# A change to a kernel

A Trainium2 kernel in Tile for eight cores. Each change is traced through the code before it is run; then its result is given, and at the end why.

## The inputs

From the reference program:

~~~python
D_MODEL = 1024
BATCH = 1
SEQ = 2048
DEPTH = 1
N_MIXERS = 2
EPS = 1e-6
ATT_Q_HEADS = 16
ATT_KV_HEADS = 4
ATT_GROUP = ATT_Q_HEADS // ATT_KV_HEADS
ATT_HEAD_DIM = 64
WINDOW = 128
ATT_BLOCK = 128
REL_BUCKETS = 32
REL_MAX_DIST = 128
RET_HEADS = 4
RET_QK_DIM = D_MODEL // RET_HEADS
RET_V_DIM = 2 * RET_QK_DIM
RET_CHUNK = 128
ROPE_BASE = 10000.0
FFN_HIDDEN = -(-8 * D_MODEL // (3 * 256)) * 256
kernel_name = 'hybrid_swa_sink_retention_encoder'
_drawn_inputs = setup_float32
def setup_float32(seed: int = 0) -> dict:
    key = jax.random.key(0)
    ks = jax.random.split(key, 20)
    D = D_MODEL
    n_att = (DEPTH + N_MIXERS - 1) // N_MIXERS
    n_ret = DEPTH // N_MIXERS
    f32 = jnp.float32
    def w(k, shape, fan_in, scale=1.0):
        return jax.random.normal(k, shape, f32) * (scale * fan_in ** -0.5)
    att_qkv_w = (ATT_Q_HEADS + 2 * ATT_KV_HEADS) * ATT_HEAD_DIM
    ret_in_w = 2 * RET_HEADS * RET_QK_DIM + 2 * RET_HEADS * RET_V_DIM
    gam = 1.0 - np.exp(np.linspace(math.log(1 / 32), math.log(1 / 512), RET_HEADS))
    base_logit = jnp.asarray(np.log(gam / (1.0 - gam)), f32)
    return {
        'x': jax.random.normal(ks[0], (BATCH, SEQ, D), f32),
        'c': jax.random.normal(ks[1], (BATCH, D), f32),
        'rel_bias': jax.random.normal(ks[2], (REL_BUCKETS, ATT_Q_HEADS), f32) * 0.5,
        'att_w_qkv': w(ks[3], (n_att, D, att_qkv_w), D),
        'att_w_o': w(ks[4], (n_att, ATT_Q_HEADS * ATT_HEAD_DIM, D), ATT_Q_HEADS * ATT_HEAD_DIM),
        'att_sink': jax.random.normal(ks[5], (n_att, ATT_Q_HEADS), f32),
        'ret_w_in': w(ks[6], (n_ret, D, ret_in_w), D),
        'ret_w_o': w(ks[7], (n_ret, RET_HEADS * RET_V_DIM, D), RET_HEADS * RET_V_DIM),
        'ret_decay_fwd': base_logit[None] + 0.1 * jax.random.normal(ks[8], (n_ret, RET_HEADS), f32),
        'ret_decay_bwd': base_logit[None] + 0.1 * jax.random.normal(ks[9], (n_ret, RET_HEADS), f32),
        'ada_w': w(ks[10], (DEPTH, D, 6 * D), D, 0.5),
        'ada_b': 0.02 * jax.random.normal(ks[11], (DEPTH, 6 * D), f32),
        'mix_norm_pre': 1.0 + 0.05 * jax.random.normal(ks[12], (DEPTH, D), f32),
        'mix_norm_post': 1.0 + 0.05 * jax.random.normal(ks[13], (DEPTH, D), f32),
        'ffn_norm_pre': 1.0 + 0.05 * jax.random.normal(ks[14], (DEPTH, D), f32),
        'ffn_norm_post': 1.0 + 0.05 * jax.random.normal(ks[15], (DEPTH, D), f32),
        'ffn_w_in': w(ks[16], (DEPTH, D, 2 * FFN_HIDDEN), D),
        'ffn_w_out': w(ks[17], (DEPTH, FFN_HIDDEN, D), FFN_HIDDEN),
    }
def setup_float32(seed=0):
    import zlib
    import numpy as np
    out = dict(_drawn_inputs(seed))
    spreads = {}
    factors = {'att_sink': 8.0,
     'mix_norm_pre': 4.959,
     'mix_norm_post': 3.444,
     'ffn_norm_pre': 3.089,
     'ffn_norm_post': 4.093}
    for name, (base, spread) in spreads.items():
        noise = np.random.default_rng([zlib.crc32(name.encode()), seed]).standard_normal(out[name].shape)
        drawn = base * np.exp(spread * noise) if base else spread * noise
        out[name] = __import__('jax').numpy.asarray(drawn.astype(out[name].dtype))
    for name, factor in factors.items():
        out[name] = (out[name] * factor).astype(out[name].dtype)
    return out
def setup_inputs():
    return {k: jnp.asarray(v).astype(jnp.bfloat16) for k, v in setup_float32(0).items()}
~~~

## The kernel

This version passes the check below.

~~~python
import math
from contextlib import ExitStack
import ml_dtypes
import numpy as np
import concourse.bass as bass
from concourse import mybir
from concourse.libnrt import (
    PhysicalAddress,
    get_dma_mask_from_physical,
    logical_to_physical_core_id,
)
from concourse.libnrt import TRN2_NUM_CORES_PER_NODE as NODE
F32 = mybir.dt.float32
BF16 = mybir.dt.bfloat16
F16 = mybir.dt.float16
ALU = mybir.AluOpType
ACTF = mybir.ActivationFunctionType
GROUPS = [list(range(8))]
NEG = -1e30
def input_shard_spec():
    return {}
def _chip(arm):
    me = arm.logical % 8
    return me, [logical_to_physical_core_id(arm.logical - me + r, arm.node_id_4, trn_type="TRN2") for r in range(8)]
def _engines(mask):
    return bin(mask).count("1")
def _bucket_table():
    t = np.zeros((33, 512), np.float32)
    for r in range(512):
        rel = r - 255
        n = abs(rel)
        nb, max_exact = 16, 8
        nf = np.float32(max(n, 1))
        large = max_exact + int(
            np.float32(np.log(nf / np.float32(max_exact))) / np.float32(math.log(128 / max_exact)) * np.float32(nb - max_exact)
        )
        large = min(large, nb - 1)
        t[(nb if rel > 0 else 0) + (n if n < max_exact else large), r] = 1.0
        if n > 128:
            t[32, r] = NEG
    return t
def kernel(tc, ins, outs):
    nc = tc.nc
    x = ins["x"][0]
    out = outs[0][0]
    wqkv = ins["att_w_qkv"][0]
    wo = ins["att_w_o"][0]
    adaw = ins["ada_w"][0]
    win = ins["ffn_w_in"][0]
    wout = ins["ffn_w_out"][0]
    onehot_d = nc.inline_tensor(_bucket_table().astype(ml_dtypes.bfloat16), name="bucket_onehot")
    edge = np.zeros((8, 2), np.float32)
    edge[0, 0] = 8 * NEG
    edge[7, 1] = 8 * NEG
    edge_d = nc.inline_tensor(edge, name="edge_mask")
    ident_d = nc.inline_tensor(np.eye(128, dtype=np.float32), name="ident128")
    ones_d = nc.inline_tensor(np.ones((4, 512), ml_dtypes.bfloat16), name="ones")
    pid = nc.partition_id()
    with ExitStack() as es:
        const = es.enter_context(tc.sbuf_pool(name="const", bufs=1))
        wpool = es.enter_context(tc.sbuf_pool(name="wts", bufs=13))
        act = es.enter_context(tc.sbuf_pool(name="act", bufs=1))
        work = es.enter_context(tc.sbuf_pool(name="work", bufs=2))
        dram = es.enter_context(tc.tile_pool(name="dram", bufs=1, space=bass.MemoryType.DRAM))
        psS = es.enter_context(tc.psum_pool(name="psS", bufs=3))
        psT = es.enter_context(tc.psum_pool(name="psT", bufs=2))
        psG = es.enter_context(tc.psum_pool(name="psG", bufs=3))
        E = mybir.EngineType
        order = es.enter_context(ExitStack())
        order.enter_context(tc.manual_schedule(engines={E.PE, E.DVE, E.Activation, E.Pool, E.SP}))
        def b2k(name, dt=BF16):
            return work.tile([128, 1024], dt, name=name, tag="b2k", bufs=3)
        def wtile(name):
            return wpool.tile([128, 4096], BF16, name=name, tag="w")
        aw1 = wtile("aw1")[:, 0:2048].rearrange("p (j n) -> p j n", j=8)
        nc.sync.dma_start(
            out=aw1, in_=adaw[:, bass.ds(pid * 256, 256)].rearrange("(p j) n -> p j n", j=8)
        )
        c_sb = const.tile([128, 8], BF16, name="c_sb")
        nc.scalar.dma_start(out=c_sb[:], in_=ins["c"][0].rearrange("(p j) -> p j", j=8))
        qT = act.tile([128, 4, 2, 2, 256], F16, name="qT")
        rb = const.tile([33, 16], BF16, name="rb")
        nc.vector.memset(rb[32:33, :], 1.0)
        zero = work.tile([128, 384], BF16, name="pts", bufs=3)
        nc.vector.memset(zero[:], 0.0)
        nc.scalar.dma_start(out=rb[0:32, :], in_=ins["rel_bias"][:, :])
        oh = const.tile([33, 512], BF16, name="oh")
        nc.scalar.dma_start(out=oh[:], in_=onehot_d[:, :])
        ident_f = const.tile([128, 128], F32, name="ident_f")
        nc.scalar.dma_start(out=ident_f[:], in_=ident_d[:, :])
        nc.vector.memset(qT[64:128, :, 0, :, :], 0.0)
        nc.vector.memset(qT[0:64, :, 1, :, :], 0.0)
        ab1 = const.tile([1, 256], BF16, name="ab1")
        nc.sync.dma_start(out=ab1[:], in_=ins["ada_b"][0:1, bass.ds(pid * 256, 256)])
        xs = act.tile([128, 2, 1024], BF16, name="xs")
        nc.sync.dma_start(
            out=xs[:], in_=x[bass.ds(pid * 256, 256), :].rearrange("(t p) d -> p t d", p=128)
        )
        wkv = wtile("wkv")
        wkv_v = wkv[:].rearrange("p (k n) -> p k n", k=8)
        nc.sync.dma_start(
            out=wkv_v[:, :, 0:256], in_=wqkv[:, 1024:1280].rearrange("(k p) n -> p k n", p=128)
        )
        nrow = const.tile([16, 128], BF16, name="nrow")
        nc.scalar.dma_start(out=nrow[0:8, :], in_=ins["mix_norm_pre"][0].rearrange("(k p) -> k p", p=128))
        nc.scalar.dma_start(out=nrow[8:16, :], in_=ins["ffn_norm_pre"][0].rearrange("(k p) -> k p", p=128))
        nrd = dram.tile([8, 512], BF16, name="nrd")
        nc.gpsimd.dma_start(out=nrd[0:2, :], in_=ins["mix_norm_post"][0].rearrange("(r n) -> r n", r=2))
        nc.gpsimd.dma_start(out=nrd[2:6, :], in_=ones_d[:, :])
        nc.gpsimd.dma_start(out=nrd[6:8, :], in_=ins["ffn_norm_post"][0].rearrange("(r n) -> r n", r=2))
        one = const.tile([1, 1], F16, name="one")
        nc.vector.memset(one[:], 1.0)
        def keep_warm(n):
            w = psS.tile([128, 384], F32, name="warm", tag="s")
            for _ in range(n):
                nc.tensor.matmul(w[:, 0:256], zero[:, 0:128], zero[:, 0:256], start=True, stop=True)
        mhalf = const.tile([128, 1], F32, name="mhalf")
        nc.vector.memset(mhalf[:], -0.5)
        rx_v, xsum = [], []
        def rstd_of(ssq, name):
            r = work.tile([128, 1], F32, name=name, tag="rstd", bufs=8)
            v = const.tile([128, 1], F32, name=name + "v")
            xsum.append(v)
            nc.vector.tensor_scalar(v[:], ssq, 1024 * 1e-6, None, ALU.add)
            rx_v.append(nc.gpsimd.tensor_tensor(r[:], v[:], mhalf[:], ALU.pow))
            return r
        bvs = const.tile([128, 2, 4, 8], BF16, name="bvs")
        bvd = dram.tile([2, 512, 8], BF16, name="bvd")
        keep_warm(7)
        bvp = psG.tile([128, 4, 16], F32, name="bvp", tag="g")
        for j in range(4):
            nc.tensor.matmul(bvp[:, j, :], oh[:, j * 128 : (j + 1) * 128], rb[:], start=True, stop=True)
        nc.vector.tensor_scalar(bvs[:].rearrange("p t j h -> p j t h"), bvp[:].rearrange("p j (t h) -> p j t h", t=2), 8.0, None, ALU.mult)
        keep_warm(13)
        nc.scalar.dma_start(out=bvd[:].rearrange("t (j p) h -> p t j h", p=128), in_=bvs[:])
        m1s = work.tile([1, 256], F32, name="m1s", tag="f2k", bufs=2)
        m1 = const.tile([8, 256], F32, name="m1")
        with tc.collective(replica_groups=GROUPS, shared_outs=[m1[:]], sems=1) as cc:
            edge_sb = const.tile([128, 2], F32, name="edge_sb")
            nc.gpsimd.dma_start(
                out=edge_sb[:], in_=edge_d[bass.ds(pid, 1), :].rearrange("o n -> (o n)").partition_broadcast(128)
            )
            sink_b = const.tile([128, 16], BF16, name="sink_b")
            nc.gpsimd.dma_start(out=sink_b[:], in_=ins["att_sink"][0].partition_broadcast(128))
            th = const.tile([128, 8], F32, name="th")
            nc.scalar.activation(th[:], c_sb[:], ACTF.Tanh, scale=0.5)
            cu = const.tile([128, 8], F32, name="cu")
            nc.vector.scalar_tensor_tensor(cu[:], th[:], 1.0, c_sb[:], ALU.add, ALU.mult)
            cact = const.tile([128, 8], F16, name="cact")
            nc.vector.tensor_scalar(cact[:], cu[:], 0.5, None, ALU.mult)
            ident16 = const.tile([128, 128], F16, name="ident16")
            m1p = psG.tile([128, 512], F32, name="m1p", tag="g")
            for j in range(8):
                nc.tensor.matmul(m1p[0:1, 0:256], cact[:, j : j + 1], aw1[:, j, :], start=j == 0, stop=False)
            nc.tensor.matmul(m1p[0:1, 0:256], one[:], ab1[:], start=False, stop=True)
            keep_warm(9)
            nc.vector.tensor_copy(ident16[:], ident_f[:])
            ssq = [work.tile([128, 1], F32, name="ssq", bufs=8) for _ in range(2)]
            nc.scalar.activation(b2k("junk")[:], xs[:, 0, :], ACTF.Square, accum_out=ssq[0][:])
            nc.vector.tensor_tensor_reduce(
                b2k("junk")[:], xs[:, 1, :], xs[:, 1, :], 1.0, 0.0, ALU.mult, ALU.add, ssq[1][:]
            )
            m1s_copy = nc.vector.tensor_copy(m1s[:], m1p[0:1, 0:256])
            rx = [rstd_of(ssq[t][:], f"rx{t}") for t in range(2)]
            (recv,) = cc.sems
            inc = cc.remote_dma_broadcast_einops(m1[:], m1s[:], remote_sem=recv, repeat="R p f -> S (R p) f")
            cc.wait_inc(recv, inc, acquire=[m1[:]])
        sync_dep = mybir.DependencyInfo(mybir.DependencyClass.Sync, mybir.DependencyReason.DATA)
        bulk = []
        after = []
        def load(out_, in_, mb):
            d = nc.sync.dma_start(out=out_, in_=in_)
            if after:
                tc.add_manual_dep(d.ins, after.pop().ins.name, sync_dep)
            depth = 0.0
            for prev, size in reversed(bulk):
                depth += size
                if depth >= 1.0:
                    tc.add_manual_dep(d.ins, prev.ins.name, sync_dep)
                    break
            bulk.append((d, mb))
        wq = [wtile(f"wq{i}")[:].rearrange("p (k c) -> p k c", k=8) for i in range(2)]
        def load_columns(dst, n, c0):
            load(dst[:, :, n * 256 : (n + 1) * 256], wqkv[:, c0 : c0 + 256].rearrange("(k p) n -> p k n", p=128), 0.5)
        bias = act.tile([128, 5, 2, 128, 8], BF16, name="bias")
        def load_bias(i, j0, t):
            toep = bass.AP(bvd[:].tensor, bvd[:].offset + (t * 512 + j0) * 8, [[8, 128], [1, 1024]])
            load(bias[:, i, t], toep.rearrange("p (k h) -> p k h", h=8), 0.25)
        aw2 = wtile("aw2")[:].rearrange("p (j n) -> p j n", j=8)
        def load_aw2(i):
            load(
                aw2[:, :, i * 256 : (i + 1) * 256],
                adaw[:, bass.ds(pid * 512 + 2048 + i * 256, 256)].rearrange("(p j) n -> p j n", j=8),
                0.5,
            )
        ab2 = const.tile([4, 128], BF16, name="ab2")
        nc.sync.dma_start(
            out=ab2[:], in_=ins["ada_b"][0:1, bass.ds(pid * 512 + 2048, 512)].rearrange("o (q n) -> (o q) n", q=4)
        )
        nr = const.tile([4, 128], BF16, name="nr")
        nc.sync.dma_start(out=nr[:], in_=nrd[bass.ds(pid, 1), :].rearrange("o (q n) -> (o q) n", q=4))
        load_aw2(0)
        after.append(rx_v[1])
        load_columns(wq[0], 0, 0)
        load_bias(3, 0, 0)
        load_columns(wkv_v, 1, 1280)
        load_bias(1, 256, 0)
        load_bias(2, 128, 0)
        hT = act.tile([128, 8, 256], F16, name="hT", tag="hg0")
        xns = []
        for t in range(2):
            xns.append(b2k("xn", F16))
            nc.vector.tensor_scalar(xns[t][:], xs[:, t, :], rx[t][:], 32.0, ALU.mult, ALU.mult)
        ident = const.tile([128, 128], BF16, name="ident")
        nc.vector.tensor_copy(ident[:], ident_f[:])
        for t in range(2):
            tp = psT.tile([128, 8, 128], F16, name="tp", tag="t")
            for k in range(8):
                nc.tensor.transpose(tp[:, k, :], xns[t][:, k * 128 : (k + 1) * 128], ident16[:])
            dst = hT[:, :, (1 - t) * 128 : (2 - t) * 128]
            if t == 0:
                nc.vector.tensor_copy(dst, tp[:])
            else:
                nc.scalar.copy(dst, tp[:])
        nps = psG.tile([128, 16], BF16, name="nps", tag="g")
        nc.tensor.transpose(nps[:], nrow[:], ident[0:16, 0:16])
        ncol = const.tile([128, 16], F32, name="ncol")
        nc.vector.tensor_copy(ncol[:], nps[:])
        m2c = const.tile([128, 4], F32, name="m2c")
        def ada2_half(i):
            m2p = psG.tile([128, 2], F32, name="m2p", tag="g")
            for q in range(2):
                c0 = i * 256 + q * 128
                for j in range(8):
                    nc.tensor.matmul(
                        m2p[:, q : q + 1], aw2[:, j, c0 : c0 + 128], cact[:, j : j + 1], start=j == 0, stop=j == 7
                    )
            yield
            nc.scalar.copy(m2c[:, 2 * i : 2 * i + 2], m2p[:])
            yield
        t1 = psG.tile([128, 2, 8], F32, name="t1", tag="g")
        for h in range(2):
            nc.tensor.transpose(t1[:, h, :], m1[:, h * 128 : (h + 1) * 128], ident_f[0:8, 0:8])
        m2g0 = ada2_half(0)
        next(m2g0)
        keep_warm(8)
        sh1 = const.tile([128, 8], F32, name="sh1")
        a1 = const.tile([128, 8], F32, name="a1")
        nc.vector.tensor_copy(sh1[:].rearrange("p (r h) -> p r h", h=2), t1[:, :, 0:4].rearrange("p h r -> p r h"))
        nc.vector.scalar_tensor_tensor(
            a1[:].rearrange("p (r h) -> p r h", h=2),
            t1[:, :, 4:8].rearrange("p h r -> p r h"),
            1.0,
            ncol[:, 0:8].rearrange("p (r h) -> p r h", h=2),
            ALU.add,
            ALU.mult,
        )
        for k in range(8):
            if k in (2, 5):
                nc.scalar.activation(
                    hT[:, k, :], hT[:, k, :], ACTF.Identity, bias=sh1[:, k : k + 1], scale=a1[:, k : k + 1]
                )
            else:
                nc.vector.tensor_scalar(
                    hT[:, k, :], hT[:, k, :], a1[:, k : k + 1], sh1[:, k : k + 1], ALU.mult, ALU.add
                )
        flip = const.tile([128, 128], BF16, name="flip")
        nc.vector.tensor_copy(flip[:], ident_f[:, ::-1])
        nsink = const.tile([128, 16], F32, name="nsink")
        nc.vector.tensor_scalar(nsink[:], sink_b[:], -1.0, None, ALU.mult)
        kT = act.tile([128, 4, 4, 128], F16, name="kT")
        vv = act.tile([128, 4, 256], F16, name="vv")
        psk = [psS.tile([128, 384], F32, name="psk", tag="s") for _ in range(2)]
        for k in range(8):
            for pr in range(2):
                nc.tensor.matmul(
                    psk[pr][:, 0:256],
                    wkv_v[:, k, pr * 128 : (pr + 1) * 128],
                    hT[:, k, :],
                    start=k == 0,
                    stop=k == 7,
                )
        for n in range(2):
            for half in (slice(0, 64), slice(64, 128)):
                for pr in range(2):
                    src = psk[pr][n * 64 : n * 64 + 64, 0:256].rearrange("p (u c) -> p u c", u=2)
                    dst = kT[half, 1:3, pr * 2 + n, :]
                    k_copy = nc.scalar.copy(dst, src) if pr else nc.vector.tensor_copy(dst, src)
        after.append(k_copy)
        for _ in m2g0:
            pass
        def q_proj(n):
            ps = psG.tile([128, 2, 256], F32, name="psq", tag="g")
            w = wq[n // 2]
            for u in range(2):
                c0 = (n % 2) * 256 + u * 128
                for k in range(8):
                    nc.tensor.matmul(ps[:, u, :], w[:, k, c0 : c0 + 128], hT[:, k, :], start=k == 0, stop=k == 7)
                    if k % 4 == 3 and (u, k) != (1, 7):
                        yield
            nc.vector.tensor_copy(qT[0:64, n, 0, :, :], ps[0:64, :, ::-1])
            nc.scalar.copy(qT[64:128, n, 1, :, :], ps[64:128, :, ::-1])
            yield
        for _ in q_proj(0):
            pass
        nc.vector.tensor_scalar(bias[:, 0, 0], bias[:, 3, 0], edge_sb[:, 0:1], None, ALU.add)
        for u in range(2):
            ps = psG.tile([128, 256], F32, name="psv", tag="g")
            for k in range(8):
                nc.tensor.matmul(
                    ps[:],
                    hT[:, k, u * 128 : (u + 1) * 128],
                    wkv_v[:, k, 256:512],
                    start=k == 0,
                    stop=k == 7,
                )
            nc.scalar.copy(vv[:, 1 + u, :], ps[:])
        load_columns(wq[0], 1, 256)
        load_columns(wq[1], 0, 512)
        for i, j0 in ((3, 0), (1, 256), (2, 128)):
            load_bias(i, j0, 1)
        load_columns(wq[1], 1, 768)
        load_aw2(1)
        wot = []
        for i in range(2):
            t = wtile(f"wo{i}")
            for k in range(2):
                r0 = i * 512 + k * 256
                load(
                    t[:, k * 2048 : (k + 1) * 2048].rearrange("p (k n) -> p k n", k=2),
                    wo[r0 : r0 + 256, :].rearrange("(k p) n -> p k n", p=128),
                    0.5,
                )
            wot.append(t)
        with tc.collective(
            replica_groups=GROUPS,
            shared_outs=[t[:, d] for t in (kT, vv) for d in (0, 3)],
            sems=4,
            alternate_barrier_sems=True,
        ) as cc:
            for t, i0 in ((kT, 0), (vv, 2)):
                for arm in tc.SwitchCoreId([mybir.EngineType.Pool], n=512):
                    me, phys = _chip(arm)
                    prev, here, nxt = phys[(me + 7) % 8], phys[me], phys[(me + 1) % 8]
                    for src, dst, to, i in ((1, 0, nxt, 0), (2, 3, prev, 1)):
                        pa = PhysicalAddress.from_phys(to)
                        cc.remote_dma(
                            t[:, dst],
                            t[:, src],
                            remote_sem=cc.sems[i0 + i],
                            pid=pa.pnc,
                            routing_id=pa.rid,
                            dma_engine_mask=get_dma_mask_from_physical(here, to),
                        )
                    for dst, frm, i in ((0, prev, 0), (3, nxt, 1)):
                        cc.wait_inc(
                            cc.sems[i0 + i], _engines(get_dma_mask_from_physical(frm, here)), acquire=[t[:, dst]]
                        )
        for i, j, e in ((0, 3, 0), (4, 1, 1)):
            nc.gpsimd.tensor_scalar(bias[:, i, 1], bias[:, j, 1], edge_sb[:, e : e + 1], None, ALU.add)
        nc.gpsimd.tensor_scalar(bias[:, 4, 0], bias[:, 1, 0], edge_sb[:, 1:2], None, ALU.add)
        wit, wut = [None] * 11, []
        def load_ffn():
            for f in range(11):
                t = wtile(f"wi{f}")
                v = t[:].rearrange("p (k s n) -> p k s n", k=8, s=2)
                for s in range(2):
                    c0 = s * 2816 + f * 256
                    load(v[:, :, s, :], win[:, c0 : c0 + 256].rearrange("(k p) n -> p k n", p=128), 0.5)
                wit[f] = t
            for i in range(6):
                n = 4 if i < 5 else 2
                t = wtile(f"wu{i}")
                for k in range(n // 2):
                    r0 = i * 512 + k * 256
                    load(
                        t[:, k * 2048 : (k + 1) * 2048].rearrange("p (k n) -> p k n", k=2),
                        wout[r0 : r0 + 256, :].rearrange("(k p) n -> p k n", p=128),
                        0.5,
                    )
                wut.append(t)
        m2s = const.tile([4, 128], F16, name="m2s")
        m2 = const.tile([32, 128], F16, name="m2")
        mods2 = const.tile([128, 16], F32, name="mods2")
        sh2, a2 = mods2[:, 0:8], mods2[:, 8:16]
        G = [act.tile([128, 1024], F32, name=f"G{i}") for i in range(2)]
        def ada2_send():
            yield from ada2_half(1)
            m2r = psG.tile([128, 128], F32, name="m2r", tag="g")
            nc.tensor.transpose(m2r[0:4, :], m2c[:], ident_f[:])
            yield
            m2b = work.tile([4, 128], F32, name="m2b", bufs=1)
            nc.vector.tensor_tensor(m2b[:], m2r[0:4, :], ab2[:], ALU.add)
            nc.vector.tensor_tensor(m2s[:], m2b[:], nr[:], ALU.mult)
            with tc.collective(replica_groups=GROUPS, shared_outs=[m2[:]], sems=1) as cc:
                (recv,) = cc.sems
                inc = cc.remote_dma_broadcast_einops(m2[:], m2s[:], remote_sem=recv, repeat="R p f -> S (R p) f")
                cc.wait_inc(recv, inc, acquire=[m2[:]])
            yield
        def ada2_use():
            for i, r in enumerate((0, 1, 6, 7)):
                ps = psG.tile([128, 512], F32, name="psg", tag="g")
                for q in range(4):
                    row = r * 4 + q
                    nc.tensor.matmul(
                        ps[:, q * 128 : q * 128 + 128],
                        ident16[0:32, row : row + 1].to_broadcast([32, 128]),
                        m2[:],
                        start=True,
                        stop=True,
                    )
                nc.scalar.mul(G[i // 2][:, (i % 2) * 512 : (i % 2) * 512 + 512], ps[:], 32.0)
                yield
        def ada2_columns():
            t2 = psG.tile([128, 32], F32, name="t2", tag="g")
            nc.tensor.matmul(t2[:], m2[:], ident16[0:32, 0:32], start=True, stop=True)
            nc.vector.tensor_copy(sh2, t2[:, 8:16])
            nc.vector.scalar_tensor_tensor(a2, t2[:, 16:24], 1.0, ncol[:, 8:16], ALU.add, ALU.mult)
        aT = [act.tile([128, 8, 128], BF16, name=f"aT{b}", tag=f"ah{b}") for b in range(2)]
        def attention(b):
            nmax = work.tile([128, 16], F32, name="nmax")
            ssum = work.tile([128, 16], F32, name="ssum")
            an = work.tile([128, 1024], BF16, name="an", bufs=2)[:].rearrange("p (h d) -> p h d", h=16)
            ps, ptss, pvs, ess = {}, {}, {}, {}
            def scores(i):
                h, n = i, i // 4
                s = psS.tile([128, 384], F32, name="s", tag="s")
                nc.tensor.matmul(
                    s[:].rearrange("p (j k) -> p j k", j=3),
                    qT[:, n, i % 2, i % 4 // 2, b * 128 : (b + 1) * 128],
                    kT[:, b : b + 3, n, :],
                    start=True,
                    stop=True,
                )
                nc.vector.tensor_tensor_reduce(
                    s[:].rearrange("p (j k) -> p j k", j=3),
                    s[:].rearrange("p (j k) -> p j k", j=3),
                    bias[:, 2 * b : 2 * b + 3, h // 8, :, h % 8],
                    -0.125,
                    nsink[:, h : h + 1],
                    ALU.add,
                    ALU.min,
                    nmax[:, h : h + 1],
                )
                p = work.tile([128, 384], BF16, name="p", bufs=5)
                nc.scalar.activation(
                    p[:], s[:], ACTF.Exp, bias=nmax[:, h : h + 1], scale=-1.0, accum_out=ssum[:, h : h + 1]
                )
                ps[i] = p
            def turn(i):
                p = ps.pop(i)
                pt = psT.tile([128, 3, 128], BF16, name="pt", tag="t")
                for j in range(3):
                    nc.tensor.transpose(pt[:, j, :], p[:, j * 128 : (j + 1) * 128], ident[:])
                pts = work.tile([128, 3, 128], BF16, name="pts", bufs=3)
                if i % 2 == 0:
                    nc.vector.tensor_copy(pts[:], pt[:])
                else:
                    nc.scalar.copy(pts[:], pt[:])
                ptss[i] = pts
            def sinks(pr):
                hs = slice(pr * 8, pr * 8 + 8)
                ess[pr] = work.tile([128, 8], F32, name="es")
                nc.vector.tensor_tensor(ess[pr][:], nmax[:, hs], nsink[:, hs], ALU.subtract)
                nc.scalar.activation(ess[pr][:], ess[pr][:], ACTF.Exp)
            def weigh(i):
                pr, d0 = i // 8, i // 4 * 64
                if i % 8 == 0:
                    pvs[pr] = psG.tile([128, 8, 64], F32, name="pv", tag="g")
                pts = ptss.pop(i)
                for j in range(3):
                    nc.tensor.matmul(
                        pvs[pr][:, i % 8, :],
                        pts[:, j, :],
                        vv[:, b + j, d0 : d0 + 64],
                        start=j == 0,
                        stop=j == 2,
                    )
                if i % 8 == 7:
                    hs = slice(pr * 8, pr * 8 + 8)
                    es_ = ess.pop(pr)
                    nc.vector.tensor_tensor(es_[:], es_[:], ssum[:, hs], ALU.add)
                    rin = work.tile([128, 8], F32, name="rin")
                    nc.vector.reciprocal(rin[:], es_[:])
                    nc.vector.tensor_tensor(
                        an[:, hs, :], pvs[pr][:], rin[:].unsqueeze(2).to_broadcast([128, 8, 64]), ALU.mult
                    )
            for i in range(16 + 6):
                if i < 16:
                    scores(i)
                if 0 <= i - 3 < 16:
                    turn(i - 3)
                if i in (9, 17):
                    sinks(i // 8 - 1)
                if 0 <= i - 5 < 16:
                    weigh(i - 5)
                if i in (17, 21):
                    pr = i // 4 - 4
                    at = psT.tile([128, 4, 128], BF16, name="at", tag="t")
                    for k in range(4):
                        h = pr * 8 + 2 * k
                        nc.tensor.transpose(at[:, k, :], an[:, h : h + 2, :].rearrange("p a d -> p (a d)"), flip[:])
                    dst = aT[b][:, pr * 4 : pr * 4 + 4, :]
                    if pr:
                        nc.vector.tensor_copy(dst, at[:])
                    else:
                        nc.scalar.copy(dst, at[:])
                yield
        def ssq_half(sq, ps, i):
            junk = b2k("junk")
            nc.scalar.activation(junk[:, 0:512], ps[:], ACTF.Square, accum_out=sq[:, i : i + 1])
        def rstd_of_halves(sq, name):
            r = work.tile([128, 1], F32, name=name, tag="rstd", bufs=8)
            v = work.tile([128, 1], F32, name=name + "v", tag="rstd", bufs=8)
            nc.vector.scalar_tensor_tensor(v[:], sq[:, 0:1], 1024 * 1e-6, sq[:, 1:2], ALU.add, ALU.add)
            nc.gpsimd.tensor_tensor(r[:], v[:], mhalf[:], ALU.pow)
            return r
        x2 = [act.tile([128, 1024], F32, name=f"x2_{b}") for b in range(2)]
        h2T, gT = [None, None], [None, None]
        def attn_out(b):
            sq = work.tile([128, 2], F32, name="sq", bufs=4)
            xy = work.tile([128, 2], F32, name="xy", bufs=2)
            yy = work.tile([128, 2], F32, name="yy", bufs=2)
            for i in range(2):
                ps = psG.tile([128, 512], F32, name="pso", tag="g")
                sl = slice(i * 512, (i + 1) * 512)
                for k in range(8):
                    wv = wot[k // 4][:].rearrange("p (k n) -> p k n", k=4)
                    nc.tensor.matmul(ps[:], aT[b][:, k, :], wv[:, k % 4, sl], start=k == 0, stop=k == 7)
                    if k in (1, 3, 5):
                        yield
                ssq_half(sq, ps, i)
                if i:
                    r = rstd_of_halves(sq, "ro")
                nc.vector.tensor_tensor(x2[b][:, sl], ps[:], G[0][:, sl], ALU.mult)
                junk = b2k("junk")
                nc.vector.tensor_tensor_reduce(
                    junk[:, 512:1024],
                    x2[b][:, sl],
                    xs[:, b, sl],
                    2.0,
                    xy[:, 0:1] if i else 0.0,
                    ALU.mult,
                    ALU.add,
                    xy[:, i : i + 1],
                )
                nc.scalar.activation(junk[:, 0:512], x2[b][:, sl], ACTF.Square, accum_out=yy[:, i : i + 1])
                yield
            v = work.tile([128, 1], F32, name="r2v", tag="rstd", bufs=8)
            r2 = work.tile([128, 1], F32, name="r2", tag="rstd", bufs=8)
            nc.vector.tensor_tensor(v[:], yy[:, 0:1], yy[:, 1:2], ALU.add)
            nc.vector.scalar_tensor_tensor(v[:], v[:], r[:], xy[:, 1:2], ALU.mult, ALU.add)
            nc.vector.scalar_tensor_tensor(v[:], v[:], r[:], xsum[b][:], ALU.mult, ALU.add)
            nc.vector.tensor_scalar(v[:], v[:], 1024 * 1e-6, None, ALU.max)
            nc.gpsimd.tensor_tensor(r2[:], v[:], mhalf[:], ALU.pow)
            yield
            for i in range(2):
                sl = slice(i * 512, (i + 1) * 512)
                nc.vector.scalar_tensor_tensor(x2[b][:, sl], x2[b][:, sl], r[:], xs[:, b, sl], ALU.mult, ALU.add)
            yield
            xn = b2k("xn", F16)
            for i in range(2):
                sl = slice(i * 512, (i + 1) * 512)
                nc.vector.tensor_scalar(xn[:, sl], x2[b][:, sl], r2[:], 32.0, ALU.mult, ALU.mult)
            yield
            h2T[b] = act.tile([128, 8, 128], BF16, name=f"h2T{b}", tag=f"ah{b}")
            for half in range(2):
                tp = psG.tile([128, 4, 128], F16, name="tp", tag="g")
                for j in range(4):
                    k = half * 4 + j
                    nc.tensor.transpose(tp[:, j, :], xn[:, k * 128 : (k + 1) * 128], ident16[:])
                for j in range(4):
                    k = half * 4 + j
                    dst = h2T[b][:, k, :]
                    if half == 0:
                        nc.vector.tensor_scalar(
                            dst, tp[:, j, :], a2[:, k : k + 1], sh2[:, k : k + 1], ALU.mult, ALU.add
                        )
                    else:
                        nc.scalar.activation(
                            dst, tp[:, j, :], ACTF.Identity, bias=sh2[:, k : k + 1], scale=a2[:, k : k + 1]
                        )
            yield
        def ffn_in(b):
            gT[b] = act.tile([128, 22, 128], BF16, name=f"gT{b}", tag=f"hg{b}")
            for f in range(11):
                v = wit[f][:].rearrange("p (k s n) -> p k s n", k=8, s=2)
                ps = psG.tile([128, 4, 128], F32, name="psf", tag="g")
                for m in range(4):
                    for k in range(8):
                        nc.tensor.matmul(
                            ps[:, m, :],
                            v[:, k, m // 2, (m % 2) * 128 : (m % 2) * 128 + 128],
                            h2T[b][:, k, :],
                            start=k == 0,
                            stop=k == 7,
                        )
                    if m < 3:
                        yield
                t = work.tile([128, 2, 128], F32, name="tanh", bufs=2)
                nc.scalar.activation(t[:], ps[:, 0:2, :], ACTF.Tanh, scale=0.5)
                u = work.tile([128, 2, 128], F32, name="u", bufs=1)
                nc.vector.scalar_tensor_tensor(u[:], t[:], 1.0, ps[:, 0:2, :], ALU.add, ALU.mult)
                nc.vector.scalar_tensor_tensor(
                    gT[b][:, 2 * f : 2 * f + 2, :], u[:], 0.5, ps[:, 2:4, :], ALU.mult, ALU.mult
                )
                yield
        mine = [None, None]
        pieces = [slice(i * 256, i * 256 + 256) for i in range(4)]
        def ffn_out(b):
            sq = work.tile([128, 3], F32, name="sq3", bufs=2)
            r = work.tile([128, 1], F32, name="ry", tag="rstd", bufs=8)
            v = work.tile([128, 1], F32, name="ryv", tag="rstd", bufs=8)
            mine[b] = b2k(f"mine{b}")
            tmp = [work.tile([128, 512], F32, name="tmp", tag="f2k", bufs=2) for _ in range(2)]
            for i, (c0, c1) in enumerate(((0, 512), (512, 768), (768, 1024))):
                ps = psG.tile([128, 512], F32, name="psy", tag="g")
                w = c1 - c0
                for k in range(22):
                    n = 4 if k < 20 else 2
                    wv = wut[k // 4][:, : n * 1024].rearrange("p (k n) -> p k n", k=n)
                    nc.tensor.matmul(ps[:, 0:w], gT[b][:, k, :], wv[:, k % 4, c0:c1], start=k == 0, stop=k == 21)
                junk = b2k("junk")
                nc.scalar.activation(junk[:, 0:w], ps[:, 0:w], ACTF.Square, accum_out=sq[:, i : i + 1])
                if i == 1:
                    nc.vector.scalar_tensor_tensor(v[:], sq[:, 0:1], 1024 * 1e-6, sq[:, 1:2], ALU.add, ALU.add)
                if i == 2:
                    nc.vector.tensor_tensor(v[:], v[:], sq[:, 2:3], ALU.add)
                    nc.gpsimd.tensor_tensor(r[:], v[:], mhalf[:], ALU.pow)
                t = tmp[c0 // 512][:, c0 % 512 : c0 % 512 + w]
                nc.vector.tensor_tensor(t, ps[:, 0:w], G[1][:, c0:c1], ALU.mult)
            for sl in pieces:
                lo = sl.start % 512
                t = tmp[sl.start // 512][:, lo : lo + sl.stop - sl.start]
                nc.vector.scalar_tensor_tensor(mine[b][:, sl], t, r[:], x2[b][:, sl], ALU.mult, ALU.add)
        def gather(b):
            ev = [wtile(f"ev{b}{i}") for i in range(2)]
            rows = out.rearrange("(r t p) d -> t r p d", r=8, t=2)[b]
            def slot(r, n=1):
                return ev[r // 4][:, (r % 4) * 1024 : (r % 4 + n) * 1024]
            with tc.collective(
                replica_groups=GROUPS, shared_outs=[e[:] for e in ev], sems=2 * len(pieces), alternate_barrier_sems=True
            ) as cc:
                ffn_out(b)
                for arm in tc.SwitchCoreId([E.Pool, E.SP, E.Activation], n=512):
                    me, phys = _chip(arm)
                    root = PhysicalAddress.from_phys(phys[0])
                    masks = [get_dma_mask_from_physical(p, phys[0]) for p in phys]
                    if me:
                        for h, c in enumerate(pieces):
                            cc.remote_dma(
                                slot(me)[:, c],
                                mine[b][:, c],
                                remote_sem=cc.sems[h * 2 + me // 4],
                                pid=root.pnc,
                                routing_id=root.rid,
                                dma_engine_mask=masks[me],
                            )
                    else:
                        for c in pieces:
                            nc.scalar.dma_start(out=rows[0][:, c], in_=mine[b][:, c])
                        cc.wait_entry_barrier(synchronizes=[e[:] for e in ev])
                        for h, c in enumerate(pieces):
                            for p, (r0, n) in enumerate(((1, 3), (4, 4))):
                                src = slot(r0, n).rearrange("p (r d) -> p r d", r=n)[:, :, c]
                                cc.wait_inc(
                                    cc.sems[h * 2 + p], sum(map(_engines, masks[r0 : r0 + n])), acquire=[src]
                                )
                                nc.sync.dma_start(
                                    out=rows[r0 : r0 + n].rearrange("r p d -> p r d")[:, :, c], in_=src
                                )
        def stay_warm(n, scores=False):
            w = psS.tile([128, 384], F32, name="warm", tag="s") if scores else psG.tile([128, 512], F32, name="warm", tag="g")
            for _ in range(n):
                nc.tensor.matmul(
                    w[:, 0:256].rearrange("p (a b) -> p a b", a=2), kT[:, 1, 0, :], kT[:, 1, 0:2, :], start=True, stop=True
                )
        def run(gen, n):
            return done in [next(gen, done) for _ in range(n)]
        def finish(gen):
            for _ in gen:
                pass
        done = object()
        def first(gen, n=1, offset=400):
            with tc.high_priority(offset=offset):
                return run(gen, n)
        at0, at1 = attention(0), attention(1)
        o0, o1 = attn_out(0), attn_out(1)
        f0, f1 = ffn_in(0), ffn_in(1)
        q1, q2, q3, m2g = q_proj(1), q_proj(2), q_proj(3), ada2_send()
        g2g = ada2_use()
        order.close()
        order.enter_context(tc.manual_schedule(engines={E.Pool, E.SP}))
        for i in range(4):
            first(at0, 1, 800)
            first(q1, 1, 700)
        load_ffn()
        for i in range(4):
            first(at0, 1, 800)
            first(q2, 1, 700)
        for i in range(4):
            first(at0, 1, 800)
            first(m2g, 1, 700)
            first(q3, 1, 700)
        finish(m2g)
        first(at0, 5, 800)
        for n in (1, 1, 1, 1, 1):
            first(at0, 1, 800)
            run(at1, n)
        finish(at0)
        first(g2g, 2)
        ada2_columns()
        for n in (0, 1, 0, 1, 0, 1, 0, 1):
            first(o0, 1, 800)
            run(at1, n)
        for n, warm in zip((1, 1, 1, 0, 0), (8, 4, 0, 0, 0)):
            first(o0, 1, 800)
            run(at1, n)
            if warm:
                stay_warm(warm)
        while not first(o0, 1, 800):
            pass
        for f in range(44):
            run(f0, 1)
            if f % 2:
                if run(at1, 1):
                    first(o1)
        finish(f0)
        while not first(o1):
            pass
        finish(f1)
        finish(g2g)
        gather(0)
        gather(1)
~~~

## The check

Each version is built for the chip and then run in the instruction-level simulator with its race detector on. The run must end, and the outputs must be finite and agree with the reference within bounds. A version can fail by a data race, a semaphore race, a deadlock, NaN or inf, wrong values, a read of memory that it has not written, or a refusal by the build. The simulator fills memory that was never written with NaN and refuses most reads of bytes that still belong to an earlier tile. Tile gives a tile its slot at its first write; tiles of one tag take their slots in the order in which the code first writes them, while other ready work may be reordered; a deadlock over slots is found when the kernel is built.

## Change 1, to the kernel above

~~~diff
--- before.py
+++ after.py
@@ -550,13 +550,13 @@
             r2 = work.tile([128, 1], F32, name="r2", tag="rstd", bufs=8)
             nc.vector.tensor_tensor(v[:], yy[:, 0:1], yy[:, 1:2], ALU.add)
             nc.vector.scalar_tensor_tensor(v[:], v[:], r[:], xy[:, 1:2], ALU.mult, ALU.add)
-            nc.vector.scalar_tensor_tensor(v[:], v[:], r[:], xsum[b][:], ALU.mult, ALU.add)
-            nc.vector.tensor_scalar(v[:], v[:], 1024 * 1e-6, None, ALU.max)
-            nc.gpsimd.tensor_tensor(r2[:], v[:], mhalf[:], ALU.pow)
+            last = nc.vector.scalar_tensor_tensor(v[:], v[:], r[:], xsum[b][:], ALU.mult, ALU.add)
+            nc.gpsimd.tensor_scalar(r2[:], v[:], 1024 * 1e-6, -0.5, ALU.max, ALU.pow)
             yield
             for i in range(2):
                 sl = slice(i * 512, (i + 1) * 512)
-                nc.vector.scalar_tensor_tensor(x2[b][:, sl], x2[b][:, sl], r[:], xs[:, b, sl], ALU.mult, ALU.add)
+                d = nc.vector.scalar_tensor_tensor(x2[b][:, sl], x2[b][:, sl], r[:], xs[:, b, sl], ALU.mult, ALU.add)
+                tc.add_manual_dep(d.ins, last.ins.name, sync_dep)
             yield
             xn = b2k("xn", F16)
             for i in range(2):
@@ -710,21 +710,25 @@
         finish(at0)
         first(g2g, 2)
         ada2_columns()
-        for n in (0, 1, 0, 1, 0, 1, 0, 1):
+        for n in (0, 1, 0, 1, 0, 1, 0, 0):
             first(o0, 1, 800)
             run(at1, n)
-        for n, warm in zip((1, 1, 1, 0, 0), (8, 4, 0, 0, 0)):
+        for n, warm in zip((0, 1, 0, 0), (8, 4, 0, 0)):
             first(o0, 1, 800)
             run(at1, n)
             if warm:
                 stay_warm(warm)
         while not first(o0, 1, 800):
             pass
+        wo_left = 8
         for f in range(44):
             run(f0, 1)
-            if f % 2:
+            if at1 is not None and f % 2:
                 if run(at1, 1):
-                    first(o1)
+                    at1 = None
+            elif at1 is None and (wo_left > 0 or f % 2):
+                first(o1)
+                wo_left -= 1
         finish(f0)
         while not first(o1):
             pass
~~~

### Trace

1. The diff, in order.
   - `attn_out`, r2: the DVE `max` and the Pool `tensor_tensor` pow become one Pool `tensor_scalar(r2, v, 1024 * 1e-6, -0.5, ALU.max, ALU.pow)`. It touches `v` and `r2`, both [128,1] F32, tag "rstd", 8 slots. The preceding DVE instruction is kept as `last`.
   - `attn_out`, x2: each of the two `x2` updates gets a manual edge to `last`.
   - First driver loop: the last `n` goes from 1 to 0.
   - Second driver loop: 5 trips with n (1,1,1,0,0) become 4 trips with n (0,1,0,0).
   - The `f` loop: `at1 = None` once finished, a counter `wo_left = 8`, and `o1` stepped on different `f`.

2. Is the new Pool instruction legal and equal in value? Before, it was max(v, 1024e-6), then that to the power `mhalf` = -0.5. Now op0 is max with 1024e-6 and op1 is pow with -0.5: the same formula in the same order. Both operands are in SBUF, so the rule that GpSimd cannot touch PSUM is not met. Pool already runs `nc.gpsimd.tensor_scalar(bias[:, i, 1], ...)` and `nc.gpsimd.tensor_tensor(..., ALU.pow)`. The combination of pow with an immediate on Pool appears nowhere else in the kernel. The Trainium skill does not say whether Pool's tensor_scalar takes pow, so a little doubt stays. No printed line refuses it.

3. Who orders `v`? The removed DVE max wrote `v` in place and Pool waited on it. Now Pool reads `v` straight after `last` writes it. That is a tracked read-after-write on one tile, so Tile puts a semaphore wait on Pool for `last`. Nothing writes `v` afterwards. `r2` is written by Pool and read by the DVE `nc.vector.tensor_scalar(xn[:, sl], ..., r2[:], 32.0, ...)`, tracked as before. The only wait that goes is the one for the removed instruction.

4. Can the manual edge make a cycle? Its form is `tc.add_manual_dep(d.ins, last.ins.name, sync_dep)`, the form used in `load`, where the first argument is the later instruction. Here `d` is created after `last`, so the edge points backwards in code. `last` depends on `v`, `r`, `xsum[b]`, `yy` and `xy`, none of which comes from the updated `x2`. The `yy` and `xy` reads of `x2` precede `d` too. `sync_dep` is defined before any generator body runs, and both results have `.ins`, as `k_copy` does. Both instructions are on DVE, and the edge makes `d` wait for `last`, which needs nothing from `d`. No cycle forms.

5. Steps of `at1`. `attention` yields 22 times. Five steps come with the end of `at0`. The first loop gives 3 (trips 2, 4, 6) and the second gives 1, so 9 are done (i = 0..8). In the `f` loop, f = 1, 3, ..., 25 are 13 odd values: i = 9..21, total 22. At f = 27 the next step returns `done` and `at1 = None`. Both `at` transposes (i = 17 at f = 17, i = 21 at f = 25) are written by then, so all of `aT[1]` exists. Nothing after the loop names `at1`.

6. Steps of `o0`. Yields: 4 per half (8), then r2, x2, xn, h2T: 12. The loops give 8 + 4 = 12, and `while not first(o0, 1, 800)` takes the thirteenth, which ends it. `h2T[0]` is therefore emitted before `ffn_in(0)` first reads it. Before the change the thirteenth step was inside the second loop.

7. Steps of `o1`. Does it start before `aT[1]`? At f = 27 the first branch runs and only sets `None`; the `elif` is not taken. From f = 28 to 35 `wo_left` falls from 8 to 0 (8 steps, all the output matmuls). Then odd f = 37, 39, 41, 43 give r2, x2, xn, h2T. That is 12, and the final `while` ends it. `h2T[1]` is complete before `finish(f1)`. It reuses tag "ah1" after the last reads of `aT[1]`, which come in the eighth step.

8. Is there a deadlock over psG, tag "g", 3 slots? Lifetimes in code order decide it.
   - `pv` 0 of `at1` is first written at i = 5 (second trip of the first loop) and last read at i = 12, now f = 7. `pv` 1 lives from i = 13 (f = 9) to i = 20 (f = 23). They never overlap.
   - With `o0`: one `pv` plus one `pso` is 2.
   - The `warm` tiles come on `o0` steps 9 and 10, after both `pso` are read: at most 2.
   - Step 12: one `pv` plus two `tp` is 3, even if both `tp` are held.
   - In the `f` loop: `psf` plus `pv` is 2. From f = 28, `psf` plus `pso` is 2, and at f = 43 `psf` is read out in the same trip before two `tp`.
   - So code order never needs a fourth slot, and each holder's readers do not wait on a later "g" tile.

9. The other tags. `s` (3) and `t` (2) are released within their own step. `p` has 5 slots: `scores(i)` runs ahead of `turn(i-3)`, so 4 are live. `pts` has 3 and at most 3 are live. `b2k` has 3; `xn` spans one yield and the `f` loop allocates none. "rstd" has 8: each `attn_out` takes 4, and `o0` ends before `o1` starts. `sq` takes 2 of 4, `xy` and `yy` 2 of 2.

10. The weights, tag "w", 13 slots. Order: aw1, wkv, aw2, wq0, wq1, wo0, wo1 are 7, then wi0..wi5 fill the pool. wi6..wi10 take the slots of the first five, whose readers end with `q_proj` and `ada2_half`. wu0 and wu1 want wo0 and wo1, both read out by the eighth step of `o1`, now at f = 35. Does `o1` or `f0` wait on any wu? `ffn_in` reads only `wit`, loaded earlier on SP; `wut` is first read in `ffn_out`. wu2 onwards wait for wi0.., last read by `f1`, which needs no wu either. The chain runs forward only.

11. Pool and SP stay in code order. On Pool, the rstd and r2 instructions of `o0` precede those of `o1`, as before, and none waits on a later Pool instruction. SP has no moved instruction. Collectives, remote DMAs and their semaphore counts are untouched. In PSUM, every matmul group keeps its own tile and its own `start`, and `warm` still reads only the written `kT[:, 1, 0, :]` and `kT[:, 1, 0:2, :]`.

12. Weighing. No certain fault was found. The riskiest new access is Pool's read of `v` directly after `last`, closed by Tile's dependency on that tile. The riskiest operand is pow with an immediate on Pool, which would end in a build refusal if disallowed. The schedule shift changes only when complete steps are emitted: 22, 12 and 12 steps still all occur before their consumers. The forecast is a pass.

Verdict before the run: it passes the check (chance of passing: 85 in 100).

### Result

The version was refused by the build.

~~~text
AssertionError: tensor_scalar on nc.gpsimd: op0=max and op1=pow must each be one of bypass, add, subtract, mult, max, min, is_equal, is_gt, is_ge, is_le, is_lt, the Pool engine's TENSOR_SCALAR op set (neuron-cc: NCC_IXCG966 "Instruction engine check failed (Pool)"; a bit-vector op pair is a Vector-engine-only form there, NCC_IBIR766). not_equal and the bit-vector ops run on nc.vector.tensor_scalar; divide, pow, mod and abs_max on neither engine's tensor_scalar
~~~

## Trying a fix

The message says that `tensor_scalar` on `nc.gpsimd` got op0=max and op1=pow, and that each must be in Pool's TENSOR_SCALAR set. max is listed there; pow is named as legal on neither engine's `tensor_scalar`. The change's line `nc.gpsimd.tensor_scalar(r2[:], v[:], 1024 * 1e-6, -0.5, ALU.max, ALU.pow)` brings this about when `attn_out` is first stepped that far. Step 2 of the trace doubted this pair but let it stand. The other Pool powers, in `rstd_of`, `rstd_of_halves` and `ffn_out`, are `tensor_tensor` with `mhalf`, and the other Pool `tensor_scalar` lines only add. A repair must take pow out of `tensor_scalar`; to keep the change's aim, it should also leave the clamp off DVE. Pool's `max` in place on `v`, followed by the `tensor_tensor` pow used before the change, does both; moving the clamp back to DVE would undo the change's aim.

~~~diff
--- before.py
+++ after.py
@@ -552,5 +552,6 @@
             nc.vector.scalar_tensor_tensor(v[:], v[:], r[:], xy[:, 1:2], ALU.mult, ALU.add)
             last = nc.vector.scalar_tensor_tensor(v[:], v[:], r[:], xsum[b][:], ALU.mult, ALU.add)
-            nc.gpsimd.tensor_scalar(r2[:], v[:], 1024 * 1e-6, -0.5, ALU.max, ALU.pow)
+            nc.gpsimd.tensor_scalar(v[:], v[:], 1024 * 1e-6, None, ALU.max)
+            nc.gpsimd.tensor_tensor(r2[:], v[:], mhalf[:], ALU.pow)
             yield
             for i in range(2):
~~~

Pool's `tensor_scalar` now carries only max, and pow returns to the form that the passing kernel used, with the same values. Pool waits for `last`, and the second Pool instruction reads `v` on the same partitions through a tracked dependency. No tile or slot is added. What remains is a fault that the refusal hid: the manual edges to `last`, or slot order under the shifted steps. The counts of 22, 12 and 12 steps hold on recounting, so a pass is expected. Chance of passing: 88 in 100.

The patched version passed the check.

The run confirms that taking pow out of `tensor_scalar` cures the fault for the check: the clamp stays on Pool, and pow returns to `tensor_tensor`. The patch gives up the single Pool instruction, so `v` now passes through two with a dependency between them. The patched version was not run on a chip. No other printed line has the form.

## Why change 1 failed

The rule comes from the message: an op must be in the set of the instruction form on the engine that runs it, and the set for Pool's `tensor_scalar` excludes `ALU.pow`. Before the change the exponent sat in the `mhalf` tile and the power was a `tensor_tensor`, which that set does not govern.

On a chip. The build refuses this version, so no program exists and nothing reaches a chip.

The trace in hindsight. Step 2 went wrong. It noted that "The combination of pow with an immediate on Pool appears nowhere else in the kernel" and then closed on "No printed line refuses it", which is the absence of a rule. Its evidence came from two different instructions: a Pool `tensor_scalar` with `ALU.add`, and a Pool `tensor_tensor` with `ALU.pow`. Neither shows pow in `tensor_scalar`.

The printed code held a hint: the constant -0.5 is kept as a tile by `nc.vector.memset(mhalf[:], -0.5)`, and every power goes through `tensor_tensor` with `mhalf`, though an immediate would be simpler. That suggests that the other form was unavailable but does not prove it. Step 12 named the right operand and outcome, yet the forecast stayed a pass.

The counts in steps 5 to 7 (22, 12 and 12 yields) recount correctly, and the patched version keeps that schedule and passed. Two side remarks are false as written, without effect on the result. Step 9 says that the `f` loop allocates no `b2k` tile, but the steps of `o1` inside it allocate `junk` and `xn`; `ffn_in` allocates none. Step 11 says that every matmul group keeps its own tile, but `psf` holds four groups and `pv` eight, one after another.

To carry over. When a change moves an ALU op into another instruction form or onto another engine, check that op for that form on that engine: pow in Pool's `tensor_tensor` says nothing of pow in its `tensor_scalar`, and by the message the Vector engine's `tensor_scalar` does not take pow either. A constant tile kept only to feed `tensor_tensor` is a hint that `tensor_scalar` refuses the op.
